# A change to a kernel

A Trainium2 kernel in Tile for eight cores. Each change is traced through the code before it is run; then its result is given, and at the end why.

## The inputs

From the reference program:

~~~python
D_MODEL = 1024
BATCH = 1
SEQ = 1024
DEPTH = 2
GRID_W = 64
N_HEADS = 16
N_KV_HEADS = 4
HEAD_DIM = D_MODEL // N_HEADS
GROUP = N_HEADS // N_KV_HEADS
Q_BLOCK = 128
ROPE_THETA = 10000.0
ATTN_QKV = N_HEADS * HEAD_DIM + 2 * N_KV_HEADS * HEAD_DIM
GLA_HEADS = 4
GLA_DK = D_MODEL // 2 // GLA_HEADS
GLA_DV = D_MODEL // GLA_HEADS
GLA_QK = GLA_HEADS * GLA_DK
GLA_V = GLA_HEADS * GLA_DV
GATE_RANK = 16
GATE_TAU = 16.0
GLA_CHUNK = 64
GLA_IN = 2 * GLA_QK + 2 * GLA_V + 2 * GATE_RANK
D_FF = 4 * D_MODEL
N_MIXERS = 2
N_ATTN = (DEPTH + 1) // 2
N_GLA = DEPTH // 2
EPS = 1e-6
kernel_name = 'hybrid_gqa_axialrope_bigla_sqrelu'
_drawn_inputs = setup_float32
def setup_float32(seed: int = 0) -> dict:
    key = jax.random.key(0)
    ks = jax.random.split(key, 16)
    nrm = lambda k, shape, fan_in: jax.random.normal(k, shape, jnp.float32) * (fan_in ** -0.5)
    gain = lambda k, shape: 1.0 + 0.05 * jax.random.normal(k, shape, jnp.float32)
    return {
        'x': jax.random.normal(ks[0], (BATCH, SEQ, D_MODEL), jnp.float32),
        'norm_mix': gain(ks[1], (DEPTH, D_MODEL)),
        'norm_mlp': gain(ks[2], (DEPTH, D_MODEL)),
        'attn_w_qkv': nrm(ks[3], (N_ATTN, D_MODEL, ATTN_QKV), D_MODEL),
        'attn_q_norm': gain(ks[4], (N_ATTN, HEAD_DIM)),
        'attn_k_norm': gain(ks[5], (N_ATTN, HEAD_DIM)),
        'attn_w_o': nrm(ks[6], (N_ATTN, N_HEADS * HEAD_DIM, D_MODEL), N_HEADS * HEAD_DIM),
        'gla_w_in': nrm(ks[7], (N_GLA, D_MODEL, GLA_IN), D_MODEL),
        'gla_w_gate_up': nrm(ks[8], (N_GLA, 2, GATE_RANK, GLA_QK), GATE_RANK),
        'gla_b_gate': 0.1 * jax.random.normal(ks[9], (N_GLA, 2, GLA_QK), jnp.float32),
        'gla_out_norm': gain(ks[10], (N_GLA, GLA_DV)),
        'gla_w_o': nrm(ks[11], (N_GLA, GLA_V, D_MODEL), GLA_V),
        'mlp_w_in': nrm(ks[12], (DEPTH, D_MODEL, D_FF), D_MODEL),
        'mlp_w_out': nrm(ks[13], (DEPTH, D_FF, D_MODEL), D_FF),
        'final_norm': gain(ks[14], (D_MODEL,)),
    }
def setup_float32(seed=0):
    import zlib
    import numpy as np
    out = dict(_drawn_inputs(seed))
    spreads = {}
    factors = {'attn_q_norm': 8.0, 'attn_k_norm': 8.0, 'gla_b_gate': 3.001, 'gla_out_norm': 2.938}
    for name, (base, spread) in spreads.items():
        noise = np.random.default_rng([zlib.crc32(name.encode()), seed]).standard_normal(out[name].shape)
        drawn = base * np.exp(spread * noise) if base else spread * noise
        out[name] = __import__('jax').numpy.asarray(drawn.astype(out[name].dtype))
    for name, factor in factors.items():
        out[name] = (out[name] * factor).astype(out[name].dtype)
    return out
def setup_inputs():
    return {k: jnp.asarray(v).astype(jnp.bfloat16) for k, v in setup_float32(0).items()}
~~~

## The kernel

This version passes the check below. Parts that the changes do not touch are left out, as marked.

~~~python
import numpy as np
import ml_dtypes
from concourse import mybir, bass
from concourse.libnrt import PhysicalAddress, get_dma_mask_from_physical, logical_to_physical_core_id
AF = mybir.ActivationFunctionType
OP = mybir.AluOpType
AX = mybir.AxisListType
ET = mybir.EngineType
F32 = mybir.dt.float32
BF = mybir.dt.bfloat16
F16 = mybir.dt.float16
GROUPS = [list(range(8))]
EPS = 1e-6
NBF = ml_dtypes.bfloat16
def input_shard_spec():
    return {"x": (None, ("core_a", "core_b", "hbm"), None), "mlp_w_in": (None, None, "hbm"),
            "mlp_w_out": (None, "hbm", None)}
def _peers(arm):
    me = arm.logical % 8
    base = arm.logical - me
    out = []
    for r in range(8):
        ph = logical_to_physical_core_id(base + r, arm.node_id_4, trn_type="TRN2")
        out.append((r, PhysicalAddress.from_phys(ph), get_dma_mask_from_physical(arm.pa.phys, ph)))
    return me, out
# ... lines 26 to 55 left out
    same = (j // 64) == (c // 64)
# ... lines 57 to 83 left out
def kernel(tc, ins, outs):
    nc = tc.nc
    V, S, T, G = nc.vector, nc.scalar, nc.tensor, nc.gpsimd
# ... lines 87 to 90 left out
    wp = tc.alloc_tile_pool(name="wp", bufs=12)
    cp = tc.alloc_tile_pool(name="cp", bufs=1)
    pp = tc.alloc_tile_pool(name="pp", bufs=1, space=bass.MemoryType.PSUM)
    ppa = tc.alloc_tile_pool(name="ppa", bufs=1, space=bass.MemoryType.PSUM)
    def psA(dt=F32, shape=(128, 1024)):
        return ppa.tile(list(shape), dt, tag="A", name="psA", bufs=2)
    def psB(dt=F32, shape=(128, 512)):
        return pp.tile(list(shape), dt, tag="B", name="psB", bufs=4)
    def ct(shape, dt, name, bufs=1):
        return cp.tile(list(shape), dt, name=name, tag=name, bufs=bufs)
    wdma = []
    gates = {}
    DEPTH = 2
    def after(i, j):
        tc.add_manual_dep(i, j.name, mybir.DependencyInfo(mybir.DependencyClass.Sync, mybir.DependencyReason.DATA),
                          reason="order")
    def behind(i, j):
        tc.add_manual_dep(i, j.name, mybir.DependencyInfo(mybir.DependencyClass.NoSync, mybir.DependencyReason.DATA),
                          reason="order")
    def load_w(src):
        t = wp.tile([128, 4096], BF, tag="w", name="w")
        a, n = src.shape[1], src.shape[2]
        v = t[:, : a * n].rearrange("p (a n) -> p a n", a=a)
        i = nc.sync.dma_start(out=v, in_=src).ins
        if len(wdma) >= DEPTH:
            after(i, wdma[-DEPTH])
        if len(wdma) in gates:
            after(i, gates.pop(len(wdma)))
        wdma.append(i)
        return v
    def bc(ap, n):
        return ap.unsqueeze(1).to_broadcast([128, n, ap.shape[-1]])
    ap_ = tc.alloc_tile_pool(name="ap", bufs=1)
    def at(shape, dt, name, bufs=1):
        return ap_.tile(list(shape), dt, name=name, tag=name, bufs=bufs)
# ... lines 126 to 131 left out
    nc.scalar.dma_start(out=cbf[:, 0:128], in_=tabs["cbf"][:, 0:128])
    nc.sync.dma_start(out=gst[:, :], in_=ins["norm_mix"].rearrange("l (k p) -> (l k) p", p=128))
    nc.scalar.dma_start(out=c16[:, 0:256], in_=tabs["c16"][:, 0:256])
    S.preload_act_table_set("natural_log_exp_and_others")
    qkn = ct([2, 128], BF, "qkn")
    for i, nm in enumerate(("attn_q_norm", "attn_k_norm")):
        nc.gpsimd.dma_start(out=qkn[i:i + 1, :].rearrange("p (a d) -> p a d", a=2),
                            in_=ins[nm][:, :].unsqueeze(1).to_broadcast([1, 2, 64]))
    wqkv = ins["attn_w_qkv"][0].rearrange("(k p) n -> p k n", p=128)
    w_k_ = load_w(wqkv[:, :, 1024:1280])
    w_v_ = load_w(wqkv[:, :, 1280:1536])
    nc.scalar.dma_start(out=cbf[:, 128:384], in_=tabs["cbf"][:, 128:384])
    nc.scalar.dma_start(out=gst2[:, :], in_=ins["norm_mlp"].rearrange("l (k p) -> (l k) p", p=128))
    rope = at([128, 256], F32, "rope")
    nc.sync.dma_start(out=rope[:], in_=tabs["rope"][bass.ds(pid_sp * 128, 128), :])
    w_q = [load_w(wqkv[:, :, 0:512]), None]
    ident = cbf[:, 0:128]
    blk64 = cbf[:, 128:256]
    onesm = cbf[:, 256:384]
    tmat = [cbf[:, 384:640], cbf[:, 640:896]]
    tsm = [cbf[:, 896:1024], cbf[:, 1024:1152]]
    ident16 = c16[:, 0:128]
    perm16 = c16[:, 128:256]
# ... lines 155 to 157 left out
    V.memset(epsT[:], EPS)
    def rsqrt(dst, src, tmp, scale=1.0):
        S.activation(tmp, src, AF.Ln, bias=epsT[0:src.shape[0]], scale=scale)
        S.activation(dst, tmp, AF.Exp, scale=-0.5)
    def norm_bc(sq, ps, name, col=False):
        for k in range(8):
            T.matmul(ps[:, 0:128], lhsT=onesm, rhs=sq[:, k, :], start=(k == 0), stop=(k == 7))
        if col:
            for k in range(8):
                T.matmul(ps[:, 128:129], lhsT=sq[:, k, :], rhs=onesm[:, 0:1], start=(k == 0), stop=(k == 7))
        tmp = ct([128, 128], F32, "rtmp")
        r = ct([128, 128], F32, name)
        rsqrt(r[:], ps[:, 0:128], tmp[:])
        return r
    ss = ct([128, 4], F32, "ss")
    sqx = ct([128, 8, 128], BF, "sq")
    S.activation(sqx[:].rearrange("p k t -> p (k t)"), xin[:], AF.Square, accum_out=ss[:, 0:1])
    rsqrt(ss[:, 2:3], ss[:, 0:1], ss[:, 1:2], scale=1.0 / 1024)
    xr = at([128, 1024], F16, "xr")
    V.tensor_scalar(xr[:], xin[:], ss[:, 2:3], None, OP.mult)
    def scaled(hg, src, g):
        for k in range(8):
            G.tensor_scalar(hg[:, k, :], src[:, k, :], g[:, k:k + 1], 0.0, OP.mult, OP.add)
    def outp(acc, w2, src, k0, k1):
        if k1 < 8:
            order = [(d, k) for k in range(k0, k1) for d in range(8)]
        else:
            order = [(d, k) for d in range(8) for k in range(k0, k1)]
        for d, k in order:
            T.matmul(acc[d // 4][:, d % 4, :], lhsT=w2[d // 4][:, k, (d % 4) * 128:(d % 4 + 1) * 128], rhs=src[:, k, :],
                     start=(k == 0 and d % 4 == 0), stop=(k == 7 and d % 4 == 3))
    def residual(acc, hprev, hg, g, hname, halves=False):
# ... lines 190 to 192 left out
        def gained(ks):
            for k in ks:
                V.scalar_tensor_tensor(xg[:, k, :], acc[k // 4][:, k % 4, :], g[:, k:k + 1], hg[:, k, :],
                                       OP.mult, OP.add)
        if not halves:
            gained(range(8))
# ... lines 199 to 217 left out
    def gain_cols(dst, src, n):
        gps = psB()
        T.matmul(gps[:, 0:n], lhsT=src, rhs=ident[0:n, 0:n], start=True, stop=True)
        V.tensor_copy(dst, gps[:, 0:n])
    warm = at([128, 512], BF, "warm")
    V.memset(warm[:], 1.0)
    def warmup(n):
        wps = psA()
        for i in range(n):
            T.matmul(wps[:, 0:512], lhsT=warm[:, 0:128], rhs=warm[:], start=True, stop=True)
    ENG = {ET.PE, ET.DVE, ET.Activation, ET.Pool}
    front = tc.manual_schedule(engines=ENG)
# ... lines 230 to 236 left out
    def kzero(g):
        lo = 64 if g % 2 == 0 else 0
        G.memset(kaug[g][lo:lo + 64, :], 0.0)
        G.memset(kaug[g][lo:lo + 1, :], 64.0)
# ... lines 241 to 245 left out
    pids = {}
    def touch(eng, rs, ss):
        if id(eng) not in pids:
            pids[id(eng)] = eng.partition_id()
        pid = pids[id(eng)]
        for r in ss:
            dsel[r] = nc.s_assert_within((pid + (7 - r)) >> 3, 0, 1)
        for r in rs:
            dirs[r] = nc.s_assert_within((pid + (8 - r)) >> 3, 0, 1)
            (eng.copy if eng is S else eng.tensor_copy)(dcp[:, r:r + 1], dtab[:, bass.ds(dirs[r], 1)])
    warmup(9)
    gain_cols(gT[:, 0:16], gst[:, :], 16)
# ... lines 258 to 264 left out
    def gain_tabs(i):
        V.tensor_scalar(rt[:, i, 0, :], rope[:, 0:128], gq[:, i:i + 1], None, OP.mult)
        V.tensor_scalar(rt[:, i, 1, :], rope[:, 128:256], gq[:, i:i + 1], None, OP.mult)
    def x_transp(ks):
        for k in ks:
            tp = psB(BF, (128, 2, 128))
            for kk in range(2):
                T.transpose(tp[:, kk, :], xin[:, (k + kk) * 128:(k + kk + 1) * 128], ident)
            S.copy(xT[:, k:k + 2, :], tp[:])
    v3 = lambda a: a.rearrange("p (n t) -> p n t", t=128)
    def rope_sq(P, w):
        sq = at([128, 512], BF, "rsq", 2)
        S.activation(sq[:, :w], P, AF.Square)
        return sq
    def rope_ab(P, n, which):
        ab = at([128, 2, 512], F16, "rab", 2)
        for u in range(2):
            V.tensor_mul(v3(ab[:, u, :n * 128]), v3(P), bc(rt[:, which, u, :], n))
        return ab
    def rope_ms(ms, sq, w):
        T.matmul(ms, lhsT=blk64, rhs=sq[:, :w], start=True, stop=True)
    def rope_rot(rot, ab, w):
        T.matmul(rot, lhsT=ident16, rhs=ab[:, 0, :w], start=True, stop=False)
        T.matmul(rot, lhsT=perm16, rhs=ab[:, 1, :w], start=False, stop=True)
    def rope_r(ms, w):
        tmp = at([128, 512], F32, "rtm", 2)
        rr = at([128, 512], F32, "rrr", 2)
        rsqrt(rr[:, :w], ms, tmp[:, :w])
        return rr
    def fill(n):
        f = psB()
        for _ in range(n):
            T.matmul(f[:], lhsT=warm[:, 0:128], rhs=warm[:], start=True, stop=True)
    def kmm(j):
        for k in range(8):
            T.matmul(kps[:, j, :], lhsT=w_k_[:, k, j * 128:(j + 1) * 128], rhs=xnT[:, k, :],
                     start=(k == 0), stop=(k == 7))
    def vmm(k0, k1):
        for k in range(k0, k1):
            T.matmul(vps_[:], lhsT=xnT[:, k, :], rhs=w_v_[:, k, :], start=(k == 0), stop=(k == 7))
# ... lines 305 to 313 left out
    vps_ = psB(F32, (128, 256))
    vmm(0, 4)
    rope_ms(kms[:, 0:256], ksq, 256)
    vmm(4, 8)
    rope_rot(krot[:, 0:256], kab, 256)
    krr = rope_r(kms[:, 0:256], 256)
    mk = V.tensor_mul(mine[:, 0:256], krot[:, 0:256], krr[:, :256]).ins
    S.copy(mine[:, 256:516].rearrange("p (g e) -> p g e", e=65)[:, :, 0:64],
           vps_[:].rearrange("p (g d) -> p g d", g=4))
    touch(S, (7,), (5, 7))
    with tc.collective(replica_groups=GROUPS, shared_outs=[kvall[:]], sems=1) as cc:
        inc = cc.remote_dma_broadcast_einops(kvall[:], mine[:], remote_sem=cc.sems[0], repeat="R p f -> S p R f")
        gain_tabs(0)
        fill(3)
        gates[len(wdma)] = mk
        w_q[1] = load_w(wqkv[:, :, 512:1024])
        for g in (2, 3):
            kzero(g)
        cc.wait_inc(cc.sems[0], inc, acquire=[kvall[:]])
    qp, qsq, qab, qms, qrot, qrr = ([None] * 4 for _ in range(6))
    def q_mm(g, k0=0, k1=8):
        if k0 == 0:
            qp[g] = psB(F32, (128, 4, 128))
        t = g // 2
        for k in range(k0, k1):
            for i in range(2):
                c = (g % 2) * 256 + i * 128
                T.matmul(qp[g][:, i, :], lhsT=w_q[t][:, k, c:c + 128], rhs=xnT[:, k, :],
                         start=(k == 0 and i == 0), stop=(k == 7 and i == 1))
    def q_ab(g):
        f = qp[g][:, 0:2, :].rearrange("p i t -> p (i t)")
        qsq[g] = rope_sq(f, 256)
        qab[g] = rope_ab(f, 2, 0)
    def q_ms(g, split=False):
        if split:
            qms[g], qrot[g] = psB()[:, 0:256], psB()[:, 0:256]
        else:
            f = qp[g][:].rearrange("p i t -> p (i t)")
            qms[g], qrot[g] = f[:, 256:512], f[:, 0:256]
        rope_ms(qms[g], qsq[g], 256)
    def q_rr(g):
        qrr[g] = rope_r(qms[g], 256)
    def q_rot(g):
        rope_rot(qrot[g], qab[g], 256)
    def q_out(g):
        p0 = 64 * (g % 2)
        for u in range(2):
            a = slice(64 * u, 64 * u + 64)
            V.tensor_mul(qa[g][p0:p0 + 64, u:u + 3:2, :], v3(qrot[g][a, :]), v3(qrr[g][a, 0:256]))
    def kall(g, r0, r1):
        j = g // 2
        return kvall[:, r0:r1, j * 128:(j + 1) * 128]
    def kcopy(g):
        lo = 0 if g % 2 == 0 else 64
        G.tensor_copy(kaug[g][lo:lo + 64, :].rearrange("p (r t) -> p r t", r=8), kall(g, 0, 8)[lo:lo + 64])
    q_mm(0)
    q_ab(0)
    q_mm(1, 0, 4)
    q_ms(0, True)
    q_rr(0)
    q_mm(1, 4, 8)
    q_rot(0)
    q_out(0)
    q_ab(1)
    kcopy(0)
    kcopy(1)
    touch(G, (), (4, 6))
    ot = at([128, 1024], F16, "ot")
    w_o = [load_w(ins["attn_w_o"][0].rearrange("(k p) n -> p k n", p=128)[:, :, t * 512:(t + 1) * 512]) for t in range(2)]
    def s1(g, i):
        ro = 64 if g % 2 == 0 else 0
        ps = psA()
        for hf in range(2):
            T.matmul(ps[:, hf * 512:(hf + 1) * 512], lhsT=qa[g][:, i, :], rhs=kall(g, hf * 4, hf * 4 + 4),
                     start=True, stop=True)
        V.reduce_max(mz[g % 2][:, i, ro:ro + 1], ps[:], axis=AX.X)
    def mrow(g, i0=0, i1=4):
        ro = 64 if g % 2 == 0 else 0
        mr = psB()
        for ii in range(i0, i1):
            T.matmul(mr[:, ii * 128:(ii + 1) * 128], lhsT=mz[g % 2][:, ii, :], rhs=identn,
                     start=(ii == i0), stop=(ii == i1 - 1))
        S.copy(qa[g][ro:ro + 1, i0:i1, :].rearrange("p i t -> p (i t)"), mr[ro:ro + 1, i0 * 128:i1 * 128])
    pvt = {}
    def s2(g, r, i0=0, i1=4):
        ps = psB()
        n = (i1 - i0) * 128
        T.matmul(ps[:, :n], lhsT=kaug[g][:, r * 128:(r + 1) * 128],
                 rhs=qa[g][:, i0:i1, :].rearrange("p i t -> p (i t)"), start=True, stop=True)
        pt = at([128, 4, 128], F16, "pt", 4)
        S.activation(pt[:, i0:i1, :].rearrange("p a c -> p (a c)"), ps[:, :n], AF.Exp, scale=0.125)
        return pt, i0, i1
    def pvm(g, r, job):
# ... lines 407 to 421 left out
    def transp(dst, src, k, idn, dt):
        tp = psB(dt, (128, 2, 128))
        for kk in range(2):
            T.transpose(tp[:, kk, :], src[:, (k + kk) * 128:(k + kk + 1) * 128], idn)
        S.copy(dst[:, k:k + 2, :], tp[:])
    def later():
        kcopy(2)
        kcopy(3)
        scaled(hgx, xT, gmlp[0])
    ppc_ = []
    def psC(dt=F32, shape=(128, 512)):
        return ppc_[0].tile(list(shape), dt, tag="C", name="psC", bufs=4)
    if True:
        pend = []
        def chunk(g, r, *hs):
            pend.append((g, r, s2(g, r, *hs)))
            if len(pend) > 2:
                pvm(*pend.pop(0))
        s1(0, 0)
        q_ms(1, True)
        q_rr(1)
        q_rot(1)
# ... lines 444 to 481 left out
        def op1(d, k):
            T.matmul(acc[d // 4][:, d % 4, :], lhsT=w_o[d // 4][:, k, (d % 4) * 128:(d % 4 + 1) * 128],
                     rhs=sT[:, k, :], start=(k == 0 and d % 4 == 0), stop=False)
        nxt = 10
        for n in range(4, 16):
# ... lines 487 to 495 left out
            elif not ppc_:
                ppa.release()
                ppc_.append(tc.alloc_tile_pool(name="ppc", bufs=1, space=bass.MemoryType.PSUM, reuse_waits="tile"))
                acc = [psC(F32, (128, 4, 128)) for _ in range(2)]
            if n == 11:
                touch(V, range(4), (0, 1, 2, 3))
            if i == 3 and g < 3:
                mrow(g + 1)
            for r in (2 * i, 2 * i + 1):
                chunk(g, r)
                if n == 5 and r == 2:
                    q_rot(3)
                    q_out(3)
                if g == 3:
                    for _ in range(4):
                        op1(*opl.pop(0))
            if n == 13:
                touch(V, range(4, 7), ())
            if i == 1:
                transp(sT, ot, 2 * (g - 1), ident16, F16)
        while pend:
            pvm(*pend.pop(0))
        ppc = ppc_[0]
        while len(opl) > 8:
            op1(*opl.pop(0))
        transp(sT, ot, 6, ident16, F16)
        while opl:
            op1(*opl.pop(0))
        outp(acc, w_o, sT, 6, 8)
    front.__exit__(None, None, None)
    x1, h1, sq1 = residual(acc, xT, hgx, gmlp[0], "h1")
    ap_.release()
    def pair_send(dst, src):
        with tc.collective(replica_groups=GROUPS, alternate_barrier_sems=True, shared_outs=[dst], sems=1) as cc:
            for arm in tc.SwitchCoreId([ET.Pool]):
                me, ps = _peers(arm)
                r, pa, msk = ps[me ^ 1]
                trig = cc.remote_dma(dst, src, remote_sem=cc.sems[0], pid=pa.pnc, routing_id=pa.rid,
                                     dma_engine_mask=msk)
            cc.wait_inc(cc.sems[0], 16, acquire=[dst])
        return trig
    mq = tc.alloc_tile_pool(name="mq", bufs=1)
    def mt_(shape, dt, name, bufs=1):
        return mq.tile(list(shape), dt, name=name, tag=name, bufs=bufs)
    def mlp(layer, xg, h, sq, last):
        win = ins["mlp_w_in"][layer].rearrange("(k p) n -> p k n", p=128)
        wout = ins["mlp_w_out"][layer].rearrange("(k p) n -> p k n", p=128)
        wi = [load_w(win[:, :, b * 512:(b + 1) * 512]) for b in range(4)]
        wo = [load_w(wout[:, b * 4:(b + 1) * 4, :]) for b in range(4)]
# ... lines 545 to 549 left out
        def inproj(b, x, kouter=False):
            hp = psB(F32, (128, 4, 128))
            for n in range(32):
                j, k = (n % 4, n // 4) if kouter else (n // 8, n % 8)
                T.matmul(hp[:, j, :], lhsT=wi[b][:, k, j * 128:(j + 1) * 128], rhs=x[:, k, :],
                         start=(n == 0) if kouter else (k == 0), stop=(k == 7 and (j == 3 or not kouter)))
            return hp
        def outb(acc, b, hh, first, fin):
            def one(j, d):
                if last:
                    T.matmul(acc[d][:], lhsT=hh[:, j, :], rhs=wo[b][:, j, d * 512:(d + 1) * 512],
                             start=(first and b == 0 and j == 0), stop=(fin and b == 3 and j == 3))
                else:
                    T.matmul(acc[d // 4][:, d % 4, :], lhsT=wo[b][:, j, d * 128:(d + 1) * 128], rhs=hh[:, j, :],
                             start=(first and b == 0 and j == 0 and d % 4 == 0),
                             stop=(fin and b == 3 and j == 3 and d % 4 == 3))
# ... lines 566 to 574 left out
        def evac(b, hp):
            t = mt_([128, 4, 128], BF, "mt", 2)
            V.scalar_tensor_tensor(t[:], hp[:], 0.0, bc(r[:], 4), OP.max, OP.mult)
            hh = mt_([128, 4, 128], BF, "mo", 4)
            S.activation(hh[:], t[:], AF.Square)
            return hh
        def evac_p(hp):
            t = mt_([128, 4, 128], BF, "mt", 2)
            S.activation(t[:], hp[:], AF.Relu)
            hh = mt_([128, 4, 128], BF, "mp", 3)
            V.tensor_mul(hh[:], t[:], t[:])
            return hh
        own = [inproj(0, xg, True), inproj(1, xg)]
        nps = psB()
        r = norm_bc(sq, nps, "rm", last)
        if last:
            rc = mt_([128, 2], F32, "rc")
            rsqrt(rc[:, 0:1], nps[:, 128:129], rc[:, 1:2])
            r2 = mt_([128, 1], F32, "rc2")
            V.tensor_mul(r2[:], rc[:, 0:1], rc[:, 0:1])
            hb = ct([128, 8, 128], BF, "xin")
            G.tensor_copy(hb[:], h[:])
        else:
            r2 = mt_([128, 128], F32, "r2m")
            V.tensor_mul(r2[:], r[:], r[:])
        own = [evac(b, own[b]) for b in range(2)]
        own += [evac(b, inproj(b, xg)) for b in (2, 3)]
        shape = (128, 512) if last else (128, 4, 128)
        accp = [psC(F32, shape) for _ in range(2)]
        hps = [evac_p(inproj(0, xp)), evac_p(inproj(1, xp))]
        outb(accp, 0, hps[0], True, True)
        hps.append(evac_p(inproj(2, xp)))
        outb(accp, 1, hps[1], True, True)
        hps.append(evac_p(inproj(3, xp)))
        outb(accp, 2, hps[2], True, True)
        outb(accp, 3, hps[3], True, True)
        fl = (lambda a: a) if last else (lambda a: a.rearrange("p a b -> p (a b)"))
        S.copy(snd[:, 0:512], fl(accp[0][:]))
        V.tensor_copy(snd[:, 512:1024], fl(accp[1][:]))
        gates[len(wdma) + 4] = pair_send(rcv[:], snd[:]).ins
        acc = [psC(F32, shape) for _ in range(2)]
        if last:
            for d in range(2):
                V.tensor_scalar(rcs[:, d * 512:(d + 1) * 512], rcv[:, d * 512:(d + 1) * 512], r2[:], None, OP.mult)
            for d in range(2):
                for k in range(d * 4, d * 4 + 4):
                    T.matmul(acc[d][:, (k % 4) * 128:(k % 4 + 1) * 128], lhsT=hb[:, k, :], rhs=ident,
                             start=(k % 4 == 0), stop=False)
                for b in range(4):
                    for j in range(4):
                        T.matmul(acc[d][:], lhsT=own[b][:, j, :], rhs=wo[b][:, j, d * 512:(d + 1) * 512],
                                 start=False, stop=False)
                T.matmul(acc[d][:], lhsT=ident, rhs=rcs[:, d * 512:(d + 1) * 512], start=False, stop=True)
        else:
            for b in range(3):
                outb(acc, b, own[b], True, False)
            v3_ = lambda a: a.rearrange("p (n t) -> p n t", t=128)
            V.tensor_mul(v3_(rcs[:]), v3_(rcv[:]), bc(r2[:], 8))
            for d in range(2):
                T.matmul(fl(acc[d][:]), lhsT=ident, rhs=rcs[:, d * 512:(d + 1) * 512], start=False, stop=False)
            outb(acc, 3, own[3], True, True)
        return acc
    PE_ORDER = tc.manual_schedule(engines={mybir.EngineType.PE})
# ... lines 638 to 641 left out
    gp = tc.alloc_tile_pool(name="gp", bufs=1)
    def gt(shape, dt, name, bufs=1, tag=None):
        return gp.tile(list(shape), dt, name=name, tag=tag or name, bufs=bufs)
    def g2k(shape, dt, name):
        return gt(shape, dt, name, 4, "t2k")
    gw = ins["gla_w_in"][0].rearrange("(k p) n -> p k n", p=128)
    def late_load(out, in_):
        after(nc.sync.dma_start(out=out, in_=in_).ins, wdma[-4])
    late_load(cbf[:, 384:1152], tabs["cbf"][:, 384:1152])
    wz = gt([128, 8, 64], BF, "wz")
    G.memset(wz[:], 0.0)
    for i in range(2):
        late_load(wz[:, :, i * 32:i * 32 + 16], gw[:, :, 3072 + i * 16:3088 + i * 16])
    wg = gt([64, 512], BF, "wg")
    for i in range(2):
        late_load(wg[i * 32:i * 32 + 16, :], ins["gla_w_gate_up"][0, i])
        late_load(wg[i * 32 + 16:i * 32 + 17, :], ins["gla_b_gate"][0, i:i + 1, :])
    mask = gt([128, 2, 128], BF, "mask")
    late_load(mask[:].rearrange("p a b -> p (a b)"), tabs["mask"][:, :])
    segt = gt([128, 136], F32, "segt")
    segm = segt[:, 0:128].rearrange("p (a b) -> p a b", a=8)
    late_load(segt[:], tabs["segm"][bass.ds(pid_sp * 128, 128), :])
    gout = gt([2, 128], BF, "gout")
    goT = gt([128, 2], F32, "goT")
    late_load(gout[:], ins["gla_out_norm"][0].rearrange("(a b) -> a b", b=128))
    gfin = gt([128, 1024], BF, "gfin")
    late_load(gfin[:], ins["final_norm"][:].unsqueeze(0).to_broadcast([128, 1024]))
    zT = gt([64, 128], F16, "zT")
    G.memset(zT[:], 1.0)
    def proj_tok(ps, w, k0=0, k1=8):
        for k in range(k0, k1):
            T.matmul(ps, lhsT=x2[:, k, :], rhs=w[:, k, :], start=(k == 0), stop=(k == 7))
    def mm_t(w, ps, h0, h1):
        for h in range(h0, h1):
            for k in range(8):
                T.matmul(ps[:, h, :], lhsT=w[:, k, h * 128:(h + 1) * 128], rhs=x2[:, k, :],
                         start=(k == 0), stop=(k == 7))
    w_k = load_w(gw[:, :, 512:1024])
    w_v = [load_w(gw[:, :, 1024 + t * 512:1536 + t * 512]) for t in range(2)]
    w_r = [load_w(gw[:, :, 2048 + t * 512:2560 + t * 512]) for t in range(2)]
    w_qg = load_w(gw[:, :, 0:512])
    w_go = [load_w(ins["gla_w_o"][0].rearrange("(k p) n -> p k n", p=128)[:, :, t * 512:(t + 1) * 512]) for t in range(2)]
    dE = gt([128, 2, 4, 256], F32, "dE")
    dN = gt([128, 2, 4, 128], F32, "dN")
    ltot = gt([128, 2, 4], F32, "ltot")
    kseg = gt([128, 2, 512], BF, "kseg")
    lg = gt([128, 2, 512], BF, "lg")
    vb = gt([128, 1024], BF, "vb")
    st = gt([128, 2, 1024], BF, "st")
    kr = gt([128, 4, 128], F32, "kr")
    qr = gt([128, 4, 128], F32, "qr")
    hg2 = ct([128, 8, 128], F32, "hg")
    rtk = gt([128, 1], F32, "rtk")
    rtkt = gt([128, 1], F32, "rtkt")
    lall = gt([128, 8, 8], F32, "lall")
    def ring(name):
        return wp.tile([128, 4096], BF, tag="w", name=name)
    st8 = [ring("st8")[:].rearrange("p (r f) -> p r f", r=8) for _ in range(2)]
    land = [ring("land")[:].rearrange("p (r f) -> p r f", r=8) for _ in range(2)]
    AB = [(0, 64), (64, 128)]
    qe = gt([128, 2, 4, 128], BF, "qe")
    ke = gt([128, 2, 4, 128], BF, "ke")
    kx = gt([128, 2, 4, 128], BF, "kx")
    qs = gt([128, 8, 128], BF, "qs")
    wx = gt([128, 8, 4, 16], F32, "wx")
    ws = gt([128, 8, 4], F32, "ws")
    wse = gt([128, 8, 4], F32, "wse")
    am = [gt([128, 4, 128], BF, "am%d" % i) for i in range(2)]
    qx = [gt([128, 4, 128], BF, "qx%d" % s) for s in range(8)]
    oss = gt([128, 4], F32, "oss")
    orr = gt([128, 4], F32, "orr")
    ort = gt([128, 4], F32, "ort")
    sTb = ct([128, 8, 128], BF, "sT")
    with tc.manual_schedule(engines={ET.PE, ET.DVE, ET.Activation, ET.Pool}):
        x2, h2, sq2 = residual(acc, h1, hg1, gmix[1], "h2", True)
        scaled(hg2, h2, gmlp[1])
        kp = psB()
        proj_tok(kp[:], w_k)
        zp = psB()
        for k in range(8):
            T.matmul(zp[0:64, 0:128], lhsT=wz[:, k, :], rhs=x2[:, k, :], start=(k == 0), stop=(k == 7))
        vps = [None, None]
        vps[0] = psB()
        gps = psB()
        T.matmul(gps[:, 0:2], lhsT=gout[:, :], rhs=ident[0:2, 0:2], start=True, stop=True)
        V.tensor_copy(goT[:], gps[:, 0:2])
        proj_tok(vps[0][:], w_v[0], 0, 1)
        r2 = norm_bc(sq2, psC(), "r2")
        rps = psC()
        for k in range(8):
            T.matmul(rps[:, 0:1], lhsT=sq2[:, k, :], rhs=onesm[:, 0:1], start=(k == 0), stop=(k == 7))
        rsqrt(rtk[:], rps[:, 0:1], rtkt[:])
        for i in range(2):
            V.tensor_mul(zT[i * 32:i * 32 + 16, :], zp[i * 32:i * 32 + 16, 0:128], r2[i * 32:i * 32 + 16, :])
        proj_tok(vps[0][:], w_v[0], 1, 6)
        lps = [psC() for _ in range(2)]
        for i in range(2):
            T.matmul(lps[i][:], lhsT=zT[i * 32:i * 32 + 17, :], rhs=wg[i * 32:i * 32 + 17, :], start=True, stop=True)
        la = [g2k([128, 512], F32, "la") for _ in range(2)]
        S.activation(la[0][:], lps[0][:], AF.Abs)
        V.tensor_scalar(la[1][:], lps[1][:], -1.0, None, OP.mult)
        V.tensor_tensor(la[1][:], la[1][:], lps[1][:], OP.max)
        for i in range(2):
            S.activation(la[i][:], la[i][:], AF.Exp, scale=-1.0)
            S.activation(la[i][:], la[i][:], AF.Ln, bias=1.0)
        proj_tok(vps[0][:], w_v[0], 6, 8)
        qps = psB(F32, (128, 4, 128))
        mm_t(w_qg, qps, 0, 4)
        for i in range(2):
            V.scalar_tensor_tensor(lg[:, i, :], lps[i][:], 0.0, la[i][:], OP.min, OP.subtract)
        V.tensor_scalar(vb[:, 0:512], vps[0][:], rtk[:], None, OP.mult)
        vps[1] = psB()
        kep = [psC() for _ in range(2)]
        tot = psC()
        for i in range(2):
            T.matmul(kep[i][:], lhsT=tsm[i], rhs=lg[:, i, :], start=True, stop=True)
            c0 = 255 if i == 0 else 192
            for h in range(4):
                T.matmul(tot[:, i * 4 + h:i * 4 + h + 1], lhsT=lg[:, i, h * 128:(h + 1) * 128],
                         rhs=tmat[i][:, c0:c0 + 1], start=(i == 0 and h == 0), stop=(i == 1 and h == 3))
            if i == 0:
                proj_tok(vps[1][:], w_v[1], 0, 3)
        kE = [g2k([128, 512], F32, "kE") for _ in range(2)]
        for i in range(2):
            S.activation(kE[i][:], kep[i][:], AF.Exp)
        V.tensor_copy(ltot[:].rearrange("p a b -> p (a b)"), tot[:, 0:8])
        for i in range(2):
            V.scalar_tensor_tensor(kseg[:, i, :], kp[:], rtk[:], kE[i][:], OP.mult, OP.mult)
        V.scalar_tensor_tensor(qr[:], qps[:], 128 ** -0.5, bc(r2[:], 4), OP.mult, OP.mult)
        bps = {}
        def bdecay(i):
            for hp in range(2):
                bp = psC(F32, (128, 2, 256))
                for h in range(2):
                    hh = hp * 2 + h
                    T.matmul(bp[:, h, :], lhsT=lg[:, i, hh * 128:(hh + 1) * 128], rhs=tmat[i],
                             start=(h == 0), stop=(h == 1))
                bps[i, hp] = bp
        def bexp_e(i):
            for hp in range(2):
                S.activation(dE[:, i, hp * 2:hp * 2 + 2], bps[i, hp][:], AF.Exp)
        def bexp_n(i):
            for hp in range(2):
                S.activation(dN[:, i, hp * 2:hp * 2 + 2], bps[i, hp][:, :, 0:128], AF.Exp, scale=-1.0)
        def states(hp):
            for i in range(2):
                sp_ = psB(F32, (128, 2, 256))
                for h in range(2):
                    hh = hp * 2 + h
                    T.matmul(sp_[:, h, :], lhsT=kseg[:, i, hh * 128:(hh + 1) * 128], rhs=vb[:, hh * 256:(hh + 1) * 256],
                             start=(h == 0), stop=(h == 1))
                f = sp_[:].rearrange("p h v -> p (h v)")
                (V.tensor_copy if i == 0 else S.copy)(st[:, i, hp * 512:(hp + 1) * 512], f)
            for r in range(8):
                eng = S if r == 7 else V
                (eng.copy if eng is S else eng.tensor_copy)(
                    st8[hp][:, r, :], st[:, bass.ds(dirs[r], 1), hp * 512:(hp + 1) * 512].rearrange("p a f -> p (a f)"))
        def q_e(i, eng):
            (a0, a1), (b0, b1) = AB if i == 0 else AB[::-1]
            q4 = qs[:, (1 - i) * 4:(2 - i) * 4, :]
            eng.tensor_mul(qe[:, i], qr[:], dE[:, i, :, 0:128])
            eng.tensor_mul(q4[:, :, b0:b1], qr[:, :, b0:b1], dE[:, i, :, 192:256])
        def q_c(i):
            (a0, a1), (b0, b1) = AB if i == 0 else AB[::-1]
            V.tensor_copy(qs[:, (1 - i) * 4:(2 - i) * 4, a0:a1], qe[:, i, :, a0:a1])
        def k_e(i):
            (a0, a1), (b0, b1) = AB if i == 0 else AB[::-1]
            G.tensor_mul(ke[:, i], kr[:], dN[:, i])
            G.tensor_mul(kx[:, i, :, a0:a1], kr[:, :, a0:a1], dE[:, i, :, 128:192])
        def k_c(i):
            (a0, a1), (b0, b1) = AB if i == 0 else AB[::-1]
            V.tensor_copy(kx[:, i, :, b0:b1], ke[:, i, :, b0:b1])
        ips = [None, None]
        def intra_mm(i):
            ps = ips[i] = psB(F32, (128, 4, 128))
            (a0, a1), (b0, b1) = AB if i == 0 else AB[::-1]
            for h in range(4):
                T.matmul(ps[:, h, a0:a1], lhsT=ke[:, i, h, :], rhs=qe[:, i, h, a0:a1], start=(h == 0), stop=False)
                T.matmul(ps[:, h, b0:b1], lhsT=kx[:, i, h, :], rhs=qe[:, i, h, b0:b1], start=False, stop=(h == 3))
        def qsel(s):
            eng = G if s in (4, 6) else S if s in (5, 7) else V
            off = dsel[s] * 4
            if eng is S:
                for h in range(4):
                    S.activation(qx[s][:, h, :], qs[:, bass.ds(off + h, 1), :].rearrange("p a t -> p (a t)"), AF.Copy,
                                 scale=wse[:, s, h:h + 1])
            else:
                eng.tensor_mul(qx[s][:], qs[:, bass.ds(off, 4), :], wse[:, s, :].unsqueeze(2).to_broadcast([128, 4, 128]))
        bdecay(0)
        proj_tok(vps[1][:], w_v[1], 3, 8)
        with tc.collective(replica_groups=GROUPS, shared_outs=[lall[:], land[0], land[1]], sems=3) as cc:
            inc0 = cc.remote_dma_broadcast_einops(lall[:], ltot[:].rearrange("p a b -> p (a b)"), remote_sem=cc.sems[0],
                                                  repeat="R p f -> S p R f")
            bexp_e(0)
            states(0)
            inc1 = cc.remote_dma_broadcast_einops(land[0], st8[0], remote_sem=cc.sems[1], rearrange="R P S F -> S P R F")
            q_e(0, G)
            bexp_n(0)
            bdecay(1)
            kps = psB(F32, (128, 4, 128))
            mm_t(w_k, kps, 0, 4)
            cc.wait_inc(cc.sems[0], inc0, acquire=[lall[:]])
            l16 = lall[:].rearrange("p r (d h) -> p h (r d)", h=4)
            G.tensor_mul(wx[:], segm.unsqueeze(2).to_broadcast([128, 8, 4, 16]),
                         l16.unsqueeze(1).to_broadcast([128, 8, 4, 16]))
            V.tensor_scalar(vb[:, 512:1024], vps[1][:], rtk[:], None, OP.mult)
            V.scalar_tensor_tensor(kr[:], kps[:], 1.0, bc(r2[:], 4), OP.mult, OP.mult)
            bexp_e(1)
            k_e(0)
            states(1)
            inc2 = cc.remote_dma_broadcast_einops(land[1], st8[1], remote_sem=cc.sems[2], rearrange="R P S F -> S P R F")
            gates[len(wdma)] = cc.last_trigger.ins
            bexp_n(1)
            k_e(1)
            V.tensor_reduce(ws[:], wx[:], axis=AX.X, op=OP.add)
            V.tensor_add(ws[:], ws[:], segt[:, 128:136].unsqueeze(2).to_broadcast([128, 8, 4]))
            S.activation(wse[:], ws[:], AF.Exp)
            rpp = [psC() for _ in range(2)]
            for t in range(2):
                proj_tok(rpp[t][:], w_r[t])
            q_c(0)
            q_e(1, V)
            q_c(1)
            k_c(0)
            intra_mm(0)
            for s in (0, 5, 1, 7, 2):
                qsel(s)
            k_c(1)
            intra_mm(1)
            qsel(3)
            qsel(4)
            cc.wait_inc(cc.sems[1], inc1, acquire=[land[0]])
            qsel(6)
            V.tensor_mul(am[0][:], ips[0][:], bc(mask[:, 0, :], 4))
            V.tensor_mul(am[1][:], ips[1][:], bc(mask[:, 1, :], 4))
            cc.wait_inc(cc.sems[2], inc2, acquire=[land[1]])
        ops = [psB(F32, (128, 2, 256)) for _ in range(2)]
        sil = g2k([128, 1024], BF, "sil")
        ob = g2k([128, 1024], BF, "ob")
        def inter(hp, hs=(0, 1)):
            for s in (0, 5, 1, 4, 7, 2, 6, 3):
                for h in hs:
                    hh = hp * 2 + h
                    T.matmul(ops[hp][:, h, :], lhsT=qx[s][:, hh, :], rhs=land[hp][:, s, h * 256:(h + 1) * 256],
                             start=(s == 0 and h == 0), stop=False)
        def fin_mm(hp):
            op = ops[hp]
            for h in range(2):
                hh = hp * 2 + h
                for i in range(2):
                    T.matmul(op[:, h, :], lhsT=am[i][:, hh, :], rhs=vb[:, hh * 256:(hh + 1) * 256],
                             start=False, stop=(i == 1 and h == 1))
        def fin_norm(hp):
            op = ops[hp]
            for h in range(2):
                hh = hp * 2 + h
                osq = gt([128, 256], BF, "osq", 2)
                S.activation(osq[:], op[:, h, :], AF.Square, accum_out=oss[:, hh:hh + 1])
            c = slice(hp * 2, hp * 2 + 2)
            rsqrt(orr[:, c], oss[:, c], ort[:, c], scale=1.0 / 256)
            for h in range(2):
                hh = hp * 2 + h
                V.scalar_tensor_tensor(ob[:, hh * 256:(hh + 1) * 256], op[:, h, :], orr[:, hh:hh + 1],
                                       sil[:, hh * 256:(hh + 1) * 256], OP.mult, OP.mult)
        def o_transp(hp):
            for j in range(2):
                tp = psB(BF, (128, 2, 128))
                for kk in range(2):
                    k = hp * 4 + 2 * kk + j
                    T.transpose(tp[:, kk, :], ob[:, k * 128:(k + 1) * 128], ident)
                dst = sTb[:, hp * 4 + j:hp * 4 + j + 3:2, :]
                if j == 0:
                    S.activation(dst, tp[:], AF.Copy, scale=goT[:, j:j + 1])
                else:
                    V.tensor_scalar(dst, tp[:], goT[:, j:j + 1], None, OP.mult)
        for t in range(2):
            S.activation(sil[:, t * 512:(t + 1) * 512], rpp[t][:], AF.Silu, scale=rtk[:])
        S.preload_act_table_set("natural_log_exp_and_others")
        inter(0)
        fin_mm(0)
        fin_norm(0)
        inter(1)
        fin_mm(1)
        acc = [psC(F32, (128, 4, 128)) for _ in range(2)]
        fin_norm(1)
        o_transp(0)
        outp(acc, w_go, sTb, 0, 4)
        o_transp(1)
        outp(acc, w_go, sTb, 4, 8)
    x3, h3, sq3 = residual(acc, h2, hg2, gmlp[1], "h1")
    with tc.manual_schedule(engines={mybir.EngineType.PE}):
        fin = mlp(1, x3, h3, sq3, True)
    fss = gt([128, 2], F32, "fss")
    fs1 = gt([128, 1], F32, "fs1")
    frt = gt([128, 1], F32, "frt")
    fr = gt([128, 1], F32, "fr")
    fo = g2k([128, 1024], BF, "fo")
    fg = [g2k([128, 512], F32, "fg") for _ in range(2)]
    with tc.manual_schedule(engines={ET.DVE, ET.Activation}):
        for t in range(2):
# ... lines 942 to 945 left out
            V.tensor_mul(fg[t][:], fin[t][:], gfin[:, t * 512:(t + 1) * 512])
        rsqrt(fr[:], fs1[:], frt[:], scale=1.0 / 1024)
        S.activation(fo[:, 0:384], fg[0][:, 0:384], AF.Copy, scale=fr[:])
        V.tensor_scalar(fo[:, 384:512], fg[0][:, 384:512], fr[:], None, OP.mult)
        V.tensor_scalar(fo[:, 512:1024], fg[1][:], fr[:], None, OP.mult)
    fin8 = [ring("fin8")[:].rearrange("p (r f) -> p r f", r=4) for _ in range(2)]
    with tc.collective(replica_groups=GROUPS, shared_outs=fin8, sems=7) as cc:
# ... lines 953 to 973 left out
~~~

## The check

Each version is built for the chip and then run in the instruction-level simulator with its race detector on. The run must end, and the outputs must be finite and agree with the reference within bounds. A version can fail by a data race, a semaphore race, a deadlock, NaN or inf, wrong values, a read of memory that it has not written, or a refusal by the build. The simulator fills memory that was never written with NaN and refuses most reads of bytes that still belong to an earlier tile. Tile gives a tile its slot at its first write; tiles of one tag take their slots in the order in which the code first writes them, while other ready work may be reordered; a deadlock over slots is found when the kernel is built.

## Change 1, to the kernel above

~~~diff
--- before.py
+++ after.py
@@ -320,7 +320,7 @@
     mk = V.tensor_mul(mine[:, 0:256], krot[:, 0:256], krr[:, :256]).ins
     S.copy(mine[:, 256:516].rearrange("p (g e) -> p g e", e=65)[:, :, 0:64],
            vps_[:].rearrange("p (g d) -> p g d", g=4))
-    touch(S, (7,), (5, 7))
+    touch(S, (6, 7), (5,))
     with tc.collective(replica_groups=GROUPS, shared_outs=[kvall[:]], sems=1) as cc:
         inc = cc.remote_dma_broadcast_einops(kvall[:], mine[:], remote_sem=cc.sems[0], repeat="R p f -> S p R f")
         gain_tabs(0)
@@ -377,7 +377,7 @@
     q_ab(1)
     kcopy(0)
     kcopy(1)
-    touch(G, (), (4, 6))
+    touch(G, (), (4, 6, 7))
     ot = at([128, 1024], F16, "ot")
     w_o = [load_w(ins["attn_w_o"][0].rearrange("(k p) n -> p k n", p=128)[:, :, t * 512:(t + 1) * 512]) for t in range(2)]
     def s1(g, i):
@@ -510,7 +510,7 @@
                     for _ in range(4):
                         op1(*opl.pop(0))
             if n == 13:
-                touch(V, range(4, 7), ())
+                touch(V, range(4, 6), ())
             if i == 1:
                 transp(sT, ot, 2 * (g - 1), ident16, F16)
         while pend:
@@ -734,10 +734,13 @@
         for i in range(2):
             V.tensor_mul(zT[i * 32:i * 32 + 16, :], zp[i * 32:i * 32 + 16, 0:128], r2[i * 32:i * 32 + 16, :])
         proj_tok(vps[0][:], w_v[0], 1, 6)
-        lps = [psC() for _ in range(2)]
-        for i in range(2):
-            T.matmul(lps[i][:], lhsT=zT[i * 32:i * 32 + 17, :], rhs=wg[i * 32:i * 32 + 17, :], start=True, stop=True)
-        la = [g2k([128, 512], F32, "la") for _ in range(2)]
+        hc = [slice(0, 256), slice(256, 512)]
+        lps = [psC(F32, (128, 2, 256)) for _ in range(2)]
+        for hp in range(2):
+            for i in range(2):
+                T.matmul(lps[hp][:, i, :], lhsT=zT[i * 32:i * 32 + 17, :], rhs=wg[i * 32:i * 32 + 17, hc[hp]],
+                         start=(i == 0), stop=(i == 1))
+        la = [g2k([128, 2, 256], F32, "la") for _ in range(2)]
         S.activation(la[0][:], lps[0][:], AF.Abs)
         V.tensor_scalar(la[1][:], lps[1][:], -1.0, None, OP.mult)
         V.tensor_tensor(la[1][:], la[1][:], lps[1][:], OP.max)
@@ -745,29 +748,32 @@
             S.activation(la[i][:], la[i][:], AF.Exp, scale=-1.0)
             S.activation(la[i][:], la[i][:], AF.Ln, bias=1.0)
         proj_tok(vps[0][:], w_v[0], 6, 8)
+        V.tensor_scalar(vb[:, 0:512], vps[0][:], rtk[:], None, OP.mult)
         qps = psB(F32, (128, 4, 128))
         mm_t(w_qg, qps, 0, 4)
-        for i in range(2):
-            V.scalar_tensor_tensor(lg[:, i, :], lps[i][:], 0.0, la[i][:], OP.min, OP.subtract)
-        V.tensor_scalar(vb[:, 0:512], vps[0][:], rtk[:], None, OP.mult)
+        V.scalar_tensor_tensor(lg[:, :, hc[0]], lps[0][:], 0.0, la[0][:], OP.min, OP.subtract)
+        V.scalar_tensor_tensor(qr[:], qps[:], 128 ** -0.5, bc(r2[:], 4), OP.mult, OP.mult)
+        V.scalar_tensor_tensor(lg[:, :, hc[1]], lps[1][:], 0.0, la[1][:], OP.min, OP.subtract)
         vps[1] = psB()
-        kep = [psC() for _ in range(2)]
+        kep = [psC(F32, (128, 2, 256)) for _ in range(2)]
+        kE = [g2k([128, 2, 256], F32, "kE") for _ in range(2)]
+        for hp in range(2):
+            for i in range(2):
+                T.matmul(kep[hp][:, i, :], lhsT=tsm[i], rhs=lg[:, i, hc[hp]], start=(i == 0), stop=(i == 1))
+            S.activation(kE[hp][:], kep[hp][:], AF.Exp)
+            if hp == 0:
+                proj_tok(vps[1][:], w_v[1], 0, 4)
         tot = psC()
         for i in range(2):
-            T.matmul(kep[i][:], lhsT=tsm[i], rhs=lg[:, i, :], start=True, stop=True)
             c0 = 255 if i == 0 else 192
             for h in range(4):
                 T.matmul(tot[:, i * 4 + h:i * 4 + h + 1], lhsT=lg[:, i, h * 128:(h + 1) * 128],
                          rhs=tmat[i][:, c0:c0 + 1], start=(i == 0 and h == 0), stop=(i == 1 and h == 3))
-            if i == 0:
-                proj_tok(vps[1][:], w_v[1], 0, 3)
-        kE = [g2k([128, 512], F32, "kE") for _ in range(2)]
-        for i in range(2):
-            S.activation(kE[i][:], kep[i][:], AF.Exp)
+        def ksegm(hp):
+            V.scalar_tensor_tensor(kseg[:, :, hc[hp]], bc(kp[:, hc[hp]], 2), rtk[:], kE[hp][:], OP.mult, OP.mult)
+        ksegm(0)
         V.tensor_copy(ltot[:].rearrange("p a b -> p (a b)"), tot[:, 0:8])
-        for i in range(2):
-            V.scalar_tensor_tensor(kseg[:, i, :], kp[:], rtk[:], kE[i][:], OP.mult, OP.mult)
-        V.scalar_tensor_tensor(qr[:], qps[:], 128 ** -0.5, bc(r2[:], 4), OP.mult, OP.mult)
+        ksegm(1)
         bps = {}
         def bdecay(i):
             for hp in range(2):
@@ -793,7 +799,7 @@
                 f = sp_[:].rearrange("p h v -> p (h v)")
                 (V.tensor_copy if i == 0 else S.copy)(st[:, i, hp * 512:(hp + 1) * 512], f)
             for r in range(8):
-                eng = S if r == 7 else V
+                eng = S if r > 5 else V
                 (eng.copy if eng is S else eng.tensor_copy)(
                     st8[hp][:, r, :], st[:, bass.ds(dirs[r], 1), hp * 512:(hp + 1) * 512].rearrange("p a f -> p (a f)"))
         def q_e(i, eng):
@@ -819,7 +825,7 @@
                 T.matmul(ps[:, h, a0:a1], lhsT=ke[:, i, h, :], rhs=qe[:, i, h, a0:a1], start=(h == 0), stop=False)
                 T.matmul(ps[:, h, b0:b1], lhsT=kx[:, i, h, :], rhs=qe[:, i, h, b0:b1], start=False, stop=(h == 3))
         def qsel(s):
-            eng = G if s in (4, 6) else S if s in (5, 7) else V
+            eng = G if s in (4, 6, 7) else S if s == 5 else V
             off = dsel[s] * 4
             if eng is S:
                 for h in range(4):
@@ -828,29 +834,28 @@
             else:
                 eng.tensor_mul(qx[s][:], qs[:, bass.ds(off, 4), :], wse[:, s, :].unsqueeze(2).to_broadcast([128, 4, 128]))
         bdecay(0)
-        proj_tok(vps[1][:], w_v[1], 3, 8)
         with tc.collective(replica_groups=GROUPS, shared_outs=[lall[:], land[0], land[1]], sems=3) as cc:
             inc0 = cc.remote_dma_broadcast_einops(lall[:], ltot[:].rearrange("p a b -> p (a b)"), remote_sem=cc.sems[0],
                                                   repeat="R p f -> S p R f")
-            bexp_e(0)
             states(0)
             inc1 = cc.remote_dma_broadcast_einops(land[0], st8[0], remote_sem=cc.sems[1], rearrange="R P S F -> S P R F")
-            q_e(0, G)
+            proj_tok(vps[1][:], w_v[1], 4, 8)
+            bexp_e(0)
+            S.activation(vb[:, 512:1024], vps[1][:], AF.Copy, scale=rtk[:])
             bexp_n(0)
-            bdecay(1)
             kps = psB(F32, (128, 4, 128))
             mm_t(w_k, kps, 0, 4)
             cc.wait_inc(cc.sems[0], inc0, acquire=[lall[:]])
             l16 = lall[:].rearrange("p r (d h) -> p h (r d)", h=4)
             G.tensor_mul(wx[:], segm.unsqueeze(2).to_broadcast([128, 8, 4, 16]),
                          l16.unsqueeze(1).to_broadcast([128, 8, 4, 16]))
-            V.tensor_scalar(vb[:, 512:1024], vps[1][:], rtk[:], None, OP.mult)
             V.scalar_tensor_tensor(kr[:], kps[:], 1.0, bc(r2[:], 4), OP.mult, OP.mult)
-            bexp_e(1)
             k_e(0)
             states(1)
             inc2 = cc.remote_dma_broadcast_einops(land[1], st8[1], remote_sem=cc.sems[2], rearrange="R P S F -> S P R F")
             gates[len(wdma)] = cc.last_trigger.ins
+            bdecay(1)
+            bexp_e(1)
             bexp_n(1)
             k_e(1)
             V.tensor_reduce(ws[:], wx[:], axis=AX.X, op=OP.add)
@@ -859,27 +864,28 @@
             rpp = [psC() for _ in range(2)]
             for t in range(2):
                 proj_tok(rpp[t][:], w_r[t])
+            sil = g2k([128, 1024], BF, "sil")
+            for t in range(2):
+                S.activation(sil[:, t * 512:(t + 1) * 512], rpp[t][:], AF.Silu, scale=rtk[:])
+            q_e(0, V)
             q_c(0)
             q_e(1, V)
             q_c(1)
             k_c(0)
+            k_c(1)
             intra_mm(0)
-            for s in (0, 5, 1, 7, 2):
+            intra_mm(1)
+            for s in (0, 1, 2, 3, 5, 4, 6):
                 qsel(s)
-            k_c(1)
-            intra_mm(1)
-            qsel(3)
-            qsel(4)
             cc.wait_inc(cc.sems[1], inc1, acquire=[land[0]])
-            qsel(6)
-            V.tensor_mul(am[0][:], ips[0][:], bc(mask[:, 0, :], 4))
-            V.tensor_mul(am[1][:], ips[1][:], bc(mask[:, 1, :], 4))
+            qsel(7)
+            for i in range(2):
+                V.tensor_mul(am[i][:], ips[i][:], bc(mask[:, i, :], 4))
             cc.wait_inc(cc.sems[2], inc2, acquire=[land[1]])
         ops = [psB(F32, (128, 2, 256)) for _ in range(2)]
-        sil = g2k([128, 1024], BF, "sil")
         ob = g2k([128, 1024], BF, "ob")
         def inter(hp, hs=(0, 1)):
-            for s in (0, 5, 1, 4, 7, 2, 6, 3):
+            for s in (0, 4, 1, 6, 2, 5, 3, 7):
                 for h in hs:
                     hh = hp * 2 + h
                     T.matmul(ops[hp][:, h, :], lhsT=qx[s][:, hh, :], rhs=land[hp][:, s, h * 256:(h + 1) * 256],
@@ -914,13 +920,12 @@
                     S.activation(dst, tp[:], AF.Copy, scale=goT[:, j:j + 1])
                 else:
                     V.tensor_scalar(dst, tp[:], goT[:, j:j + 1], None, OP.mult)
-        for t in range(2):
-            S.activation(sil[:, t * 512:(t + 1) * 512], rpp[t][:], AF.Silu, scale=rtk[:])
         S.preload_act_table_set("natural_log_exp_and_others")
         inter(0)
+        inter(1, (0,))
         fin_mm(0)
         fin_norm(0)
-        inter(1)
+        inter(1, (1,))
         fin_mm(1)
         acc = [psC(F32, (128, 4, 128)) for _ in range(2)]
         fin_norm(1)
~~~

### Trace

**Step 1. Hunks in order.**
- `touch(S, (6, 7), (5,))`, `touch(G, (), (4, 6, 7))`, `touch(V, range(4, 6), ())`: move `dirs[6]` to ScalarE and `dsel[7]` to GpSimd.
- `lps`: two psC banks, now indexed by column half `hp`, each holding both gates `i`; `la` takes the same shape.
- `vb[:, 0:512]`, `lg`, `qr`: reordered on VectorE, with `lg` written by column half.
- `kep`, `kE`, `kseg`: split by `hp`; `proj_tok(vps[1])` is cut at 4.
- `states`: r = 6, 7 go to ScalarE; `qsel`: s = 7 goes to GpSimd.
- Collective: `proj_tok`, `bexp_e(0)`, `bdecay(1)`, `q_e(0, V)` and `sil` move; the second half of `vb` goes to ScalarE.
- `inter`: new slot order; `inter(1)` is split by h around `fin_mm(0)`.

**Step 2. Register values.** Is every `dirs`/`dsel` entry read by the engine that made it? In `states`, `S if r > 5` covers 6, 7, made by S; V uses 0 to 3 from `touch(V, range(4), ...)` and 4, 5 from `range(4, 6)`. In `qsel`, G takes 4, 6, 7, made by `touch(G, ...)`; S takes 5; V takes 0 to 3, made at n == 11. All eight match on both sides, and every touch precedes its use.

**Step 3. The new `lps` matmuls.** By hand:
- hp=0, i=0: `zT[0:17]`, `wg[0:17, 0:256]`, into columns 0–255 of bank `lps[0]`, start=True.
- hp=0, i=1: `zT[32:49]`, `wg[32:49, 0:256]`, into columns 256–511 of the same bank, start=False.
- hp=1 repeats this in `lps[1]`.

As accumulation this is sound: the first clears the bank's bits, and the second finds its columns clear and overwrites.

The operands start at partitions 0 and 32 with 17 rows each, so the matmuls sit in row groups 0 and 1. The old code wrote `lps[i]`, one bank per row group. Now row groups 0 and 1 write one bank back to back, all 128 partitions, 256 columns each.

May these overlap? The Trainium skill (TensorE) says that matmuls in distinct row groups run concurrently, starting about 4 ns apart, and finish in program order. Both would therefore be writing the bank at once.

The Trainium skill (PSUM) says that different row tiles cannot access the same PSUM bank at the same time, that software must synchronise them, and that on one bank × quadrant this raises the collision error at four or more fp32 columns. Here there are 256.

**Step 4. Does anything separate the two?** Both are TensorE instructions under `manual_schedule(engines={ET.PE, ...})`. The order is a queue order; no `after(...)` or semaphore stands between them. Tile's bank tracking gives two TensorE instructions queue order only, which does not suffice across row tiles. No other matmul is issued between i=0 and i=1 either. Disjoint columns do not help, since the conflict is per bank × quadrant. The suspicion stays open as a PSUM bank conflict, present in both `hp` trips.

**Step 5. psC slots (4).** First writes in order: norm, `rps`, `lps0`, `lps1`, `kep0`, `kep1`, `tot`, two `bdecay(0)`, two `bdecay(1)`, two `rpp`, two `acc`. `kep0` and `kep1` need norm and `rps` freed, both read by `rsqrt` earlier on ScalarE. `tot` needs `lps0`, freed by the first `lg`; `bdecay(0)` needs `lps1` and `kep0`; `bdecay(1)` needs `kep1` and `tot`, freed by the `kE` exponential and `V.tensor_copy(ltot...)`. `rpp` needs the `bdecay(0)` banks, whose readers `bexp_e(0)` and `bexp_n(0)` are earlier on ScalarE. `acc` needs the `bdecay(1)` banks, read by `bexp_e(1)` and `bexp_n(1)`. There is no cycle.

**Step 6. psB slots (4) while `vps[1]` stays open.** `kp`, `zp`, `gps`, `vps0`, then `qps` and `vps1` after `goT` and `zT` read theirs. At `states(0)`, `kp` is freed by `ksegm(1)`, `vps0` by `vb`, `qps` by `qr`; `vps1` holds one slot and the two `sp_` tiles and `kps` fill three. `states(0)` reads `vb[:, 0:512]` only, so it needs nothing from the unfinished bank. `states(1)` then waits for `S.activation(vb[:, 512:1024], ...)`, whose matmuls (k 4–7) are already ahead of it on PE. Both `ips` and both `ops` fit in four slots once `kr` and the state copies have read theirs.

**Step 7. Engine order cycles.** V runs `vb`, `lg` half 0, `qr`, `lg` half 1; PE runs `qps`, `kep0`, `proj_tok` 0–4, `kep1`. `qr` needs only `qps`, ahead of `kep0`, so `kep1` gets its `lg`. In `states`, V copies i=0 and S copies i=1 before either starts on `st8`, so the cross reads of `st` resolve. `k_e(1)` on G needs `bexp_e(1)` and `bexp_n(1)`, which need `bdecay(1)`; PE reaches that without G.

**Step 8. Operand legality and unwritten bytes.** `ksegm` has one PSUM tensor (`kp`, broadcast) and one SBUF tensor (`kE`); each `lg` write has `lps` in PSUM and `la` in SBUF, all [128, 2, 256]. GpSimd's `qsel(7)` reads `qs` and `wse`, SBUF only. `qs` halves are filled by `q_e` and `q_c` before any `qsel`; `kx` by `k_e` and `k_c` before `intra_mm`.

**Step 9. Tag t2k and `inter`.** `la0, la1, kE0, kE1, sil, ob`: `sil` takes `la0`'s slot, freed by the first `lg`. `inter(1, (0,))` begins with s=0, h=0, start=True; h=1 later finds clear bits and overwrites, and `fin_mm(0)` works in another bank. Both `land` waits precede it.

**Step 10. Weighing.** Registers, slots, engine order and shapes hold. What remains is the shared `lps[hp]` bank, written by row groups 0 and 32 with queue order alone, on every schedule. A bank conflict is the forecast; the doubt is whether the simulator models overlapping row tiles, since the values would otherwise be right.

Verdict before the run: it fails with a data race (chance of passing: 45 in 100).

### Result

The version failed with a data race.

~~~text
concourse.bass_interp.WorkerRaceCondition: Worker process crashed during simulation: 1 (exit code 1), 2 (exit code 1), 3 (exit code 1), 4 (exit code 1), 7 (exit code 1), 8 (exit code 1)
Worker 1 raised bass_rust.PsumBankConflict: PSUM bank conflict (core 0): PE WRITE(psC_2896) and the earlier PE WRITE(psC_2896) both use PSUM bank 4, partitions 0-31, and nothing orders them: the earlier instruction is PE instruction #1978 and engine PE is only synchronized with PE instructions through #1950. PSUM collision: two Tensor Engine matmuls from different row tiles (stationary operands at SBUF partitions 0 and 32, tiling mode 32x128) write the same PSUM bank quadrant (partitions 0-127 and 0-127) without ordering. The PE array runs different row tiles of one tiling mode concurrently; o [cut]
Prior Instruction I-2898 :  PE Matmult wait:S[DMAHW2_88]>=64 out=[dt.float32@psC_2896_set:[[512, 128], [1, 256]]] in=[dt.bfloat16@wg_2747_set:[[512, 17], [1, 256]], dt.float16@zT_2761_set:[[128, 17], [1, 128]]] start_tensor_calc=True stop_tensor_calc=False tile_size=(32, 128) tile_position=(0, 0) ldweights=False  update:S[PE_88]++1 layer=timed_kernel
Current Instruction I-2899 :  PE Matmult wait:S[DMAHW5_88]>=64 out=[dt.float32@psC_2896_set+256:[[512, 128], [1, 256]]] in=[dt.bfloat16@wg_2747_set+16384:[[512, 17], [1, 256]], dt.float16@zT_2761_set+4096:[[128, 17], [1, 128]]] start_tensor_calc=False stop_tensor_calc=True tile_size=(32, 128) tile_position=(32, 0) ldweights=False  update:S[PE_88]++1 layer=timed_kernel
Prior Instruction Traceback:
File "kernel.py", line 741, in kernel
T.matmul(lps[hp][:, i, :], lhsT=zT[i * 32:i * 32 + 17, :], rhs=wg[i * 32:i * 32 + 17, hc[hp]],
~~~

## Trying a fix

Steps 3 and 4 found it: I-2898 and I-2899 are the i=0 and i=1 matmuls of one lps[hp], at SBUF partitions 0 and 32, in PSUM bank 4; #1978 is ordered only through #1950. Each gate needs its own bank; column halves can be split in the reads.

~~~diff
--- before.py
+++ after.py
@@ -736,10 +736,8 @@
         proj_tok(vps[0][:], w_v[0], 1, 6)
         hc = [slice(0, 256), slice(256, 512)]
-        lps = [psC(F32, (128, 2, 256)) for _ in range(2)]
-        for hp in range(2):
-            for i in range(2):
-                T.matmul(lps[hp][:, i, :], lhsT=zT[i * 32:i * 32 + 17, :], rhs=wg[i * 32:i * 32 + 17, hc[hp]],
-                         start=(i == 0), stop=(i == 1))
-        la = [g2k([128, 2, 256], F32, "la") for _ in range(2)]
+        lps = [psC() for _ in range(2)]
+        for i in range(2):
+            T.matmul(lps[i][:], lhsT=zT[i * 32:i * 32 + 17, :], rhs=wg[i * 32:i * 32 + 17, :], start=True, stop=True)
+        la = [g2k([128, 512], F32, "la") for _ in range(2)]
         S.activation(la[0][:], lps[0][:], AF.Abs)
         V.tensor_scalar(la[1][:], lps[1][:], -1.0, None, OP.mult)
@@ -752,7 +750,9 @@
         qps = psB(F32, (128, 4, 128))
         mm_t(w_qg, qps, 0, 4)
-        V.scalar_tensor_tensor(lg[:, :, hc[0]], lps[0][:], 0.0, la[0][:], OP.min, OP.subtract)
+        for i in range(2):
+            V.scalar_tensor_tensor(lg[:, i, hc[0]], lps[i][:, hc[0]], 0.0, la[i][:, hc[0]], OP.min, OP.subtract)
         V.scalar_tensor_tensor(qr[:], qps[:], 128 ** -0.5, bc(r2[:], 4), OP.mult, OP.mult)
-        V.scalar_tensor_tensor(lg[:, :, hc[1]], lps[1][:], 0.0, la[1][:], OP.min, OP.subtract)
+        for i in range(2):
+            V.scalar_tensor_tensor(lg[:, i, hc[1]], lps[i][:, hc[1]], 0.0, la[i][:, hc[1]], OP.min, OP.subtract)
         vps[1] = psB()
         kep = [psC(F32, (128, 2, 256)) for _ in range(2)]
~~~

Row tiles 0 and 32 now write separate banks, one matmul each. The column halves of lg still come in the changed order. Bank lps[0] and la[0] are now freed by the second-half lg pass, not the first; tot and sil wait longer, but kep1 already waits for that pass, so no cycle arises. Slot counts stay the same. The remaining risk is a fault further on that the early stop hid. Chance of passing: 84 in 100.

The patched version passed the check.

The run confirms the patched version, in the simulator only and not on a chip. It cures the fault. It gives up the column-half layout of `lps` and `la`: the first `lg` half now waits for both `la` passes. In the cause, "#1978 is ordered only through #1950" misreads the message: #1978 is the earlier write, and PE is synchronized only through #1950, so nothing orders that write.

## Why change 1 failed

The deciding rule is in the message and in the Trainium skill (PSUM): different row tiles of one tiling mode run concurrently and may not write one bank quadrant unordered, disjoint columns or not. Before the change, `lps[i]` gave each row tile its own bank. The fault is real on a chip too: such writes measured error 1004 from four fp32 columns upward, and here there are 256.

The trace in hindsight. Steps 3 and 4 decided it, and they hold. Step 10's open doubt, "whether the simulator models overlapping row tiles", is settled: it does, and it reports tiling mode 32x128. The second `hp` trip has the same pattern, but the report stops at the first pair. In the patched version step 5's release moves: `tot` needs `lps[0]`, which the second-half `lg` pass of gate 0 now frees. `kep[1]` is ahead of `tot` on PE and needs that pass already, so no cycle follows, and the passing run agrees.

To carry over. When a change packs matmul outputs that had separate banks into the same quadrants of one PSUM bank, compare the start partitions of the stationary operands and the tiling modes: if they fall in different row tiles of one tiling mode, disjoint columns and PE queue order do not make the writes safe.
